# A change to a kernel

A Trainium2 kernel in Tile for eight cores. Each change is traced through the code before it is run; then its result is given, and at the end why.

## The inputs

From the reference program:

~~~python
D_MODEL = 1024
BATCH = 1
SEQ = 1024
DEPTH = 1
MIX_WIDTH = D_MODEL
POOL_CH = D_MODEL // 4
POOL_GROUPS = 4
POOL_GROUP_DIM = POOL_CH // POOL_GROUPS
POOL_WINDOWS = (2, 4, 8, 16)
CONV_CH = D_MODEL // 4
DW_CONV_LEN = 31
MEM_TOKENS = 256
MEM_HEADS = 4
MEM_CH = D_MODEL // 2
MEM_HEAD_DIM = MEM_CH // MEM_HEADS
IN_PROJ_WIDTH = POOL_CH + 2 * CONV_CH + MEM_CH
N_EXPERTS = 64
TOP_K = 8
EXPERT_DIM = D_MODEL // 4
SHARED_DIM = D_MODEL // 4
ROUTED_SCALE = 2.5
MOE_BLOCK = 128
LN_EPS = 1e-5
DEEPNORM_ALPHA = float((2 * DEPTH) ** 0.25)
DEEPNORM_BETA = float((8 * DEPTH) ** -0.25)
kernel_name = "hymba_pool_conformer_memattn_moe_deepnorm"
_drawn_inputs = setup_float32
def setup_float32(seed: int = 0) -> dict:
    key = jax.random.key(0)
    ks = jax.random.split(key, 26)
    f32 = jnp.float32
    nrm = lambda k, shape, scale: jax.random.normal(k, shape, f32) * scale
    L = DEPTH
    return {
        "x": nrm(ks[0], (BATCH, SEQ, D_MODEL), 1.0),
        "mem": nrm(ks[1], (BATCH, MEM_TOKENS, D_MODEL), 1.0),
        "w_in": nrm(ks[2], (L, D_MODEL, IN_PROJ_WIDTH), D_MODEL ** -0.5),
        "w_pool": nrm(ks[3], (L, POOL_GROUPS, POOL_GROUP_DIM, POOL_GROUP_DIM), POOL_GROUP_DIM ** -0.5),
        "pool_scale": 1.0 + nrm(ks[4], (L, POOL_CH), 0.02),
        "w_dw": nrm(ks[5], (L, DW_CONV_LEN, CONV_CH), DW_CONV_LEN ** -0.5),
        "b_dw": nrm(ks[6], (L, CONV_CH), 0.02),
        "conv_norm_g": 1.0 + nrm(ks[7], (L, CONV_CH), 0.02),
        "conv_norm_b": nrm(ks[8], (L, CONV_CH), 0.02),
        "w_kv": nrm(ks[9], (L, D_MODEL, 2 * MEM_CH), D_MODEL ** -0.5),
        "w_out": nrm(ks[10], (L, MIX_WIDTH, D_MODEL), MIX_WIDTH ** -0.5 * DEEPNORM_BETA),
        "ln1_g": 1.0 + nrm(ks[11], (L, D_MODEL), 0.02),
        "ln1_b": nrm(ks[12], (L, D_MODEL), 0.02),
        "w_router": nrm(ks[13], (L, D_MODEL, N_EXPERTS), D_MODEL ** -0.5),
        "router_bias": nrm(ks[14], (L, N_EXPERTS), 0.01),
        "w_gate": nrm(ks[15], (L, N_EXPERTS, D_MODEL, EXPERT_DIM), D_MODEL ** -0.5),
        "w_up": nrm(ks[16], (L, N_EXPERTS, D_MODEL, EXPERT_DIM), D_MODEL ** -0.5),
        "w_down": nrm(ks[17], (L, N_EXPERTS, EXPERT_DIM, D_MODEL), EXPERT_DIM ** -0.5 * DEEPNORM_BETA),
        "w_gate_sh": nrm(ks[18], (L, D_MODEL, SHARED_DIM), D_MODEL ** -0.5),
        "w_up_sh": nrm(ks[19], (L, D_MODEL, SHARED_DIM), D_MODEL ** -0.5),
        "w_down_sh": nrm(ks[20], (L, SHARED_DIM, D_MODEL), SHARED_DIM ** -0.5 * DEEPNORM_BETA),
        "ln2_g": 1.0 + nrm(ks[21], (L, D_MODEL), 0.02),
        "ln2_b": nrm(ks[22], (L, D_MODEL), 0.02),
        "mem_norm_g": 1.0 + nrm(ks[23], (D_MODEL,), 0.02),
        "mem_norm_b": nrm(ks[24], (D_MODEL,), 0.02),
    }
def setup_float32(seed=0):
    import zlib
    import numpy as np
    out = dict(_drawn_inputs(seed))
    spreads = {}
    factors = {'pool_scale': 10.256,
     'b_dw': 3.132,
     'conv_norm_g': 12.042,
     'conv_norm_b': 11.91,
     'ln2_g': 20.662,
     'ln2_b': 21.341,
     'mem_norm_g': 8.0,
     'mem_norm_b': 10.68}
    for name, (base, spread) in spreads.items():
        noise = np.random.default_rng([zlib.crc32(name.encode()), seed]).standard_normal(out[name].shape)
        drawn = base * np.exp(spread * noise) if base else spread * noise
        out[name] = __import__('jax').numpy.asarray(drawn.astype(out[name].dtype))
    for name, factor in factors.items():
        out[name] = (out[name] * factor).astype(out[name].dtype)
    return out
def setup_inputs():
    return {k: jnp.asarray(v).astype(jnp.bfloat16) for k, v in setup_float32(0).items()}
~~~

## The kernel

This version passes the check below. Parts that the changes do not touch are left out, as marked.

~~~python
import numpy as np
import ml_dtypes
import concourse.bass as bass
from concourse import mybir
from concourse.libnrt import PhysicalAddress, get_dma_mask_from_physical, logical_to_physical_core_id
F32 = mybir.dt.float32
F16 = mybir.dt.float16
BF = mybir.dt.bfloat16
U32 = mybir.dt.uint32
I32 = mybir.dt.int32
ALU = mybir.AluOpType
ACTF = mybir.ActivationFunctionType
AX = mybir.AxisListType
ALL8 = ("core_a", "core_b", "hbm")
GROUPS = [list(range(8))]
ALPHA = float(2 ** 0.25)
EPS = 1e-5
CAP = 128
NX = 8
NL = 2
NP = 8 + NX + NL
def input_shard_spec():
    return {"w_kv": (None, None, ALL8)}
def _consts():
    c16 = np.zeros((128, 736), np.float16)
    c16[:, 0:128] = np.eye(128)
    c16[:, 128:256] = np.arange(CAP)[None, :] + 1
    c16[:, 320:448] = CAP
    c16[0:64, 448:512] = np.triu(np.ones((64, 64)), 1)
    c16[0:64, 512] = np.arange(64)
    c16[:, 513] = 1.0
    c16[:, 520:528] = np.arange(8)[None, :] * 128 + np.arange(128)[:, None] + 1
    c16[:, 528:535] = (np.arange(7)[None, :] + 1) * CAP
    c16[:, 544:672] = np.triu(np.ones((128, 128)))
    e = np.arange(64)
    c16[0:64, 515] = e % 8
    c16[0:64, 672:736] = (e[:, None] // 8 == e[None, :] // 8) & (e[:, None] < e[None, :])
    p16 = np.zeros((8, 128, 1032), np.float16)
    p32 = np.zeros((8, 128, 16), np.float32)
    for c in range(8):
        t0 = 128 * c
        for g, w in enumerate((2, 4, 8, 16)):
            lo = w // 2
            hi = w - 1 - lo
            for t in range(128):
                a, b = max(t0 + t - lo, 0), min(t0 + t + hi + 1, 1024)
                for s in range(a, b):
                    v = 1.0 / (b - a) - (1.0 if s == t0 + t else 0.0)
                    r = s - t0
                    if 0 <= r < 128:
                        p16[c, r, g * 128 + t] = v
                    elif r < 0:
                        p16[c, r + 16, 520 + g * 128 + t] = v
                    else:
                        p16[c, r - 128 + 16, 520 + g * 128 + t] = v
        for j in range(8):
            p16[c, 8 * c + j, 512 + j] = 1.0
        p32[c, 0:64, 12] = e // 8 == c
        p32[c, :, 10] = 0.0 if c == 0 else 1.0
        p32[c, :, 11] = 0.0 if c == 7 else 1.0
        p32[c, :, 1:9] = 8 * np.arange(8)[None, :] + c
        p32[c, :, 9] = 1024 + np.arange(128) + 1
# ... lines 63 to 66 left out
def kernel(tc, ins, outs):
# ... lines 68 to 70 left out
    V, S, G, T, SP = nc.vector, nc.scalar, nc.gpsimd, nc.tensor, nc.sync
# ... lines 72 to 79 left out
    with ExitStack() as es:
        dram = es.enter_context(tc.tile_pool(name="dram", bufs=1, space=bass.MemoryType.DRAM))
# ... lines 82 to 86 left out
        def PT(shape, dt=F16):
            return pt.tile(shape, dt, name="t", tag="t")
        def PM(shape, dt=F32):
            return pm.tile(shape, dt, name="m", tag="m")
        def PA(shape, dt=F32):
            return pa.tile(shape, dt, name="a", tag="a")
        def keep(n, cols=512):
            w = PM([128, 512])
            for _ in range(n):
                T.matmul(w[:, 0:cols], ibf, wd_s[:, 0, 0:cols], start=True, stop=True)
        xall = dram.tile([1024, 1024], F16, name="xall")
        part = dram.tile([1152, 1024], BF, name="part")
        aid = cp.tile([128, 2, 128], F16, name="aid")
        c16 = cp.tile([128, 736], F16, name="c16")
        cbf = cp.tile([128, 256], BF, name="cbf")
        p16 = cp.tile([128, 1032], F16, name="p16")
        own = cp.tile([64, 8], F16, name="own")
        p32 = cp.tile([128, 16], F32, name="p32")
        x1 = cp.tile([128, 1024], F16, name="x1")
        pw = cp.tile([128, 4], F32, name="pw")
        wg_e = wp.tile([128, 8, 8, 512], BF, name="wg_e")
        wd_e = wp.tile([128, 8, 2, 1024], BF, name="wd_e")
        wg_s = wp.tile([128, 8, 512], BF, name="wg_s")
        wd_s = wp.tile([128, 2, 1024], BF, name="wd_s")
        hTs = cp.tile([128, 2, 128], F16, name="hTs")
        ln2g = cp.tile([128, 1024], BF, name="ln2g")
        ln2b = cp.tile([128, 1024], BF, name="ln2b")
        ident = c16[:, 0:128]
        iota1 = c16[:, 128:256]
        ibf = cbf[:, 0:128]
        onesbf = cbf[:, 128:256]
        zero = wg_e[:, 4, 0:2, :].rearrange("p k c -> p (k c)")
        V.memset(zero[:], 0.0)
        V.memset(pw[:], -0.5)
        def rstd_of(dst, var_ap, n):
            G.tensor_tensor(dst, var_ap, pw[:, 0:n], ALU.pow)
        with tc.sbuf_pool(name="ap", bufs=1) as ap:
            win = ap.tile([128, 8, 1280], BF, name="win")
            diag = wg_e[:, 6:8].rearrange("p e k c -> p (e k c)")[:, 0:7936].rearrange("p (a k c) -> p a k c", a=2, k=31)
            vecs = ap.tile([2, 128], BF, name="vecs")
            vT = ap.tile([128, 2], BF, name="vT")
            kvg = wd_e[:, 6:8].rearrange("p e t c -> p (e t c)").bitcast(F16).rearrange("p (r f) -> p r f", r=8)
            kvs = ap.tile([128, 512], F16, name="kvs")
            mstk = ExitStack()
            m1 = mstk.enter_context(tc.sbuf_pool(name="m1", bufs=1))
            mem_sb = m1.tile([128, 2, 1024], BF, name="mem_sb")
            wkv = m1.tile([128, 8, 128], BF, name="wkv")
            x_sb = ap.tile([128, 1024], BF, name="x_sb")
            xh = ap.tile([32, 1024], BF, name="xh")
            wout = ap.tile([128, 8, 1024], BF, name="wout")
            wdw = ap.tile([31, 256], BF, name="wdw")
            bdw = ap.tile([1, 256], BF, name="bdw")
            cng = ap.tile([128, 256], BF, name="cng")
            cnb = ap.tile([128, 256], BF, name="cnb")
            wpl = ap.tile([128, 2, 128], BF, name="wpl")
            ln1g = ap.tile([128, 1024], BF, name="ln1g")
            ln1b = ap.tile([128, 1024], BF, name="ln1b")
            wr = ap.tile([128, 8, 64], BF, name="wr")
            rb = ap.tile([128, 64], BF, name="rb")
            V.memset(vecs[:], 0.0)
            rows = wg_e[0:1, 5, :, :].rearrange("p k c -> p (k c)").rearrange("p (i f) -> p i f", i=4)
            gbm = ap.tile([128, 2, 8], BF, name="gbm")
# ... lines 149 to 154 left out
            depth = [3]
            def paced(out_, in_, probe):
                if len(landed) >= depth[0]:
                    SP.reg_load(thr, landed[-depth[0]])
                SP.dma_start(out=out_, in_=in_)
                landed.append(probe.bitcast(I32))
            def load_expert(ev, wgt, wdt, which=(0, 1, 2), eng=None):
                for i in which:
                    dst = wdt if i == 2 else wgt[:, :, i * 256:(i + 1) * 256]
                    src = (wgd, wud, wdd)[i][:, bass.ds(ev, 1), :, :].rearrange("p o k c -> p (o k) c")
                    if eng is not None:
                        eng.dma_start(out=dst, in_=src)
                        landed.append(dst[0:1, 0, 0:2].bitcast(I32))
                        continue
                    for q in range(4):
                        if i == 2:
                            sl = (slice(None), slice(q // 2, q // 2 + 1), slice(512 * (q % 2), 512 * (q % 2) + 512))
                        else:
                            sl = (slice(None), slice(2 * q, 2 * q + 2), slice(None))
                        paced(dst[sl], src[sl], dst[sl][0:1, 0, 0:2])
            def zeros(i):
                n = 2 if i < 4 else 1
                SP.dma_start(out=part[256 * i:256 * i + 128 * n, :].rearrange("(a p) f -> p a f", p=128),
                             in_=zero[:].unsqueeze(1).to_broadcast([128, n, 1024]))
                pass
# ... lines 180 to 198 left out
            SP.dma_start(out=bdw[:], in_=ins["b_dw"][0:1, :])
            def load_wout(c):
                paced(wout[:, 2 * c:2 * c + 2, :], wout_v[:, 2 * c:2 * c + 2, :], wout[0:1, 2 * c, 0:2])
            def load_wpl(g):
                r0 = 64 * (g % 2)
                SP.dma_start(out=wpl[r0:r0 + 64, g // 2, r0:r0 + 64], in_=ins["w_pool"][0, g])
# ... lines 205 to 217 left out
            zeros(0)
            for i, nm in enumerate(("ln1_g", "ln1_b", "ln2_g", "ln2_b")):
                SP.dma_start(out=rows[:, i, :], in_=ins[nm][0:1, :])
                if i == 1:
# ... lines 222 to 233 left out
            ET = mybir.EngineType
            pe_order = ExitStack()
            pe_order.enter_context(tc.manual_schedule(engines={ET.PE}))
            memT = m1.tile([128, 8, 256], BF, name="memT")
            prod = m1.tile([128, 8, 128], F32, name="prod")
            gwh = m1.tile([128, 8, 128], F16, name="gwh")
            gwl = m1.tile([128, 8, 128], F16, name="gwl")
            for q in range(2):
                ps = PT([128, 4, 256], BF)
                for k in range(4):
                    for t in range(2):
                        T.transpose(ps[:, k, 128 * t:128 * t + 128],
                                    mem_sb[:, t, :].rearrange("p (d k) -> p k d", k=8)[:, 4 * q + k, :], ibf)
                S.copy(memT[:, 4 * q:4 * q + 4, :], ps[:])
            for q, E_ in enumerate((V, G)):
                qs = slice(4 * q, 4 * q + 4)
                E_.tensor_tensor(prod[:, qs, :], wkv[:, qs, :], gbm[:, 0, qs].unsqueeze(2).to_broadcast([128, 4, 128]), ALU.mult)
                E_.tensor_copy(gwh[:, qs, :], prod[:, qs, :])
                E_.tensor_tensor(gwl[:, qs, :], prod[:, qs, :], gwh[:, qs, :], ALU.subtract)
            stm = m1.tile([128, 2, 2, 6], F32, name="stm")
            mvm = m1.tile([128, 2, 4], F32, name="mvm")
            dgm = m1.tile([128, 4, 128], F32, name="dgm")
            onef = m1.tile([128, 128], F32, name="onef")
            idf = m1.tile([128, 128], F32, name="idf")
            G.tensor_copy(onef[:], onesbf)
            G.tensor_copy(idf[:], ibf)
            for t in range(2):
                for n in range(2):
# ... lines 262 to 269 left out
            for ct in range(2):
                T.transpose(wps[:, ct, 0:31], wdw[:, ct * 128:(ct + 1) * 128], ibf[0:31, 0:31])
            wdT = ap.tile([128, 2, 32], F32, name="wdT")
            V.tensor_scalar(wdT[:, :, 0:31], wps[:, :, 0:31], 0.5, None, ALU.mult)
            xT = ap.tile([128, 8, 160], BF, name="xT")
            xhT = ap.tile([128, 8, 32], BF, name="xhT")
            ps = PT([128, 8, 128], BF)
            for k in range(8):
                T.transpose(ps[:, k, :], x_sb[:, k * 128:(k + 1) * 128], ibf)
            S.copy(xT[:, :, 16:144], ps[:])
            cb = PM([128, 2])
            kvp = PM([128, 256])
            st = PA([128, 512])
            for k in range(8):
# ... lines 284 to 292 left out
            for i in range(4):
                T.matmul(st[:, i * 128:(i + 1) * 128], onef[:], dgm[:, i, :], start=True, stop=True)
            ps = PT([128, 8, 32], BF)
            for k in range(8):
                T.transpose(ps[:, k, :], xh[:, k * 128:(k + 1) * 128], ibf[0:32, 0:32])
            t0 = m1.tile([128, 256], F32, name="t0")
            t1 = prod[:, 0:2, :].rearrange("p a b -> p (a b)")
            cbs = ap.tile([128, 2], F32, name="cbs")
# ... lines 301 to 316 left out
            a2 = astk.enter_context(tc.sbuf_pool(name="a2", bufs=1, reuse_waits="tile"))
            def taps(ct):
                for k in range(31):
                    if k % 5 in (0, 2):
                        S.activation(diag[:, ct, k, :], ibf, ACTF.Copy, scale=wdT[:, ct, k:k + 1])
                    elif k % 10 == 4:
                        G.tensor_scalar(diag[:, ct, k, :], ibf, wdT[:, ct, k:k + 1], None, ALU.mult)
                    else:
                        V.tensor_scalar(diag[:, ct, k, :], ibf, wdT[:, ct, k:k + 1], None, ALU.mult)
            glu = ap.tile([128, 2, 160], F16, name="glu")
            for ct in range(2):
                va = PM([128, 160])
                vg = PM([128, 160])
                for k in range(8):
                    T.matmul(vg[:], win[:, k, 512 + ct * 128:640 + ct * 128], xT[:, k, :], start=(k == 0), stop=(k == 7))
                for k in range(8):
                    T.matmul(va[:], win[:, k, 256 + ct * 128:384 + ct * 128], xT[:, k, :], start=(k == 0), stop=(k == 7))
                th = ap.tile([128, 160], F32, name="th", tag="th", bufs=2)
# ... lines 335 to 337 left out
            taps(1)
            qps = PM([128, 4, 128])
            for h in range(4):
                for k in range(8):
                    T.matmul(qps[:, h, :], win[:, k, 768 + h * 128:896 + h * 128], xT[:, k, 16:144], start=(k == 0), stop=(k == 7))
            qh = ap.tile([128, 4, 128], F16, name="qh")
            ql = ap.tile([128, 4, 128], F16, name="ql")
            S.copy(qh[:], qps[:])
            V.tensor_tensor(ql[:], qps[:], qh[:], ALU.subtract)
            uo = ap.tile([128, 256], F16, name="uo")
            uh = ap.tile([32, 256], F16, name="uh")
            up = PM([128, 256])
            for k in range(8):
                T.matmul(up[:], xT[:, k, 16:144], win[:, k, 0:256], start=(k == 0), stop=(k == 7))
            S.copy(uo[:], up[:])
            up2 = PM([32, 256])
            for k in range(8):
                T.matmul(up2[:], xhT[:, k, :], win[:, k, 0:256], start=(k == 0), stop=(k == 7))
# ... lines 356 to 361 left out
            vps = PT([128, 2], BF)
            T.transpose(vps[:], vecs[:], ibf[0:2, 0:2])
            V.tensor_copy(vT[:], vps[:])
            vsb = a2.tile([128, 4, 2, 128], F16, name="vsb")
            nm = ap.tile([128, 4], F32, name="nm")
            den = ap.tile([128, 4], F32, name="den")
            rden = ap.tile([128, 4], F32, name="rden")
            pe = a2.tile([128, 4, 256], F32, name="pe")
            pn = a2.tile([128, 4, 256], F16, name="pn")
            pTs = a2.tile([128, 4, 2, 128], F16, name="pTs")
            mxT = ap.tile([128, 8, 128], F16, name="mxT")
            sc_ = 128.0 ** -0.5
            def scores(hp):
                sp_ = PM([128, 2, 256])
                for hh in range(2):
                    h = 2 * hp + hh
                    o = sp_[:, hh, :]
                    T.matmul(o, qh[:, h, :], kvg[:, h, 0:256], start=True, stop=False)
                    T.matmul(o, qh[:, h, :], kvg[:, h, 256:512], start=False, stop=False)
                    T.matmul(o, ql[:, h, :], kvg[:, h, 0:256], start=False, stop=True)
                V.tensor_reduce(nm[:, 2 * hp:2 * hp + 2], sp_[:], AX.X, ALU.max)
                V.tensor_scalar(nm[:, 2 * hp:2 * hp + 2], nm[:, 2 * hp:2 * hp + 2], -sc_, None, ALU.mult)
# ... lines 384 to 390 left out
            def ln_stats(src_list, name):
                st6 = ap.tile([128, len(src_list), 6], F32, name="st6" + name)
                mv = ap.tile([128, 4], F32, name="mv" + name)
                for i, s_ in enumerate(src_list):
                    V.bn_stats(st6[:, i, :], s_)
                V.bn_aggr(mv[:, 0:2], st6[:].rearrange("p a b -> p (a b)"))
                V.tensor_scalar(mv[:, 2:3], mv[:, 1:2], EPS, None, ALU.add)
                rstd_of(mv[:, 3:4], mv[:, 2:3], 1)
                return mv
# ... lines 400 to 402 left out
            for ct in range(2):
                o = cv[:, ct * 128:(ct + 1) * 128]
                T.matmul(o, onesbf[0:1, :], bdw[:, ct * 128:(ct + 1) * 128], start=True, stop=False)
                for k in range(31):
                    T.matmul(o, glu[:, ct, k + 1:k + 129], diag[:, ct, k, :], start=False, stop=(k == 30))
# ... lines 408 to 414 left out
            yl = a2.tile([128, 256], F32, name="yl")
            V.scalar_tensor_tensor(yl[:], cv[:], mv[:, 0:1], cng[:], ALU.subtract, ALU.mult)
            V.scalar_tensor_tensor(yl[:], yl[:], mv[:, 3:4], cnb[:], ALU.mult, ALU.add)
            yth = a2.tile([128, 256], F32, name="yth")
            S.activation(yth[:], yl[:], ACTF.Tanh, scale=0.5)
            yc = ap.tile([128, 256], F16, name="yc")
            V.scalar_tensor_tensor(yc[:], yth[:], 1.0, yl[:], ALU.add, ALU.mult)
            for hp in range(2):
# ... lines 423 to 426 left out
                S.copy(pTs[:, 2 * hp:2 * hp + 2], ps[:].rearrange("p (h t) d -> p h t d", h=2))
            dps = PM([128, 4, 128])
            for g in range(4):
                c0 = (g // 2) * 128
                T.matmul(dps[:, g, :], uo[:, c0:c0 + 128], p16[:, g * 128:(g + 1) * 128], start=True, stop=False)
                T.matmul(dps[:, g, :], uh[:, c0:c0 + 128], p16[0:32, 520 + g * 128:648 + g * 128], start=False, stop=True)
            dT = ap.tile([128, 2, 128], F16, name="dT")
            for g in range(4):
# ... lines 435 to 437 left out
            for n in range(2):
                for i in range(2):
                    T.matmul(mp[n][:], aid[:, i, :], x_sb[:, n * 512:(n + 1) * 512], start=(i == 0), stop=False)
            ops = PM([128, 4, 128])
            for h in range(4):
                for t in range(2):
                    T.matmul(ops[:, h, :], vsb[:, h, t, :], pTs[:, h, t, :], start=(t == 0), stop=(t == 1))
            yp = PM([128, 2, 128])
            for c in range(2):
                T.matmul(yp[:, c, :], wpl[:, c, :], dT[:, c, :], start=True, stop=True)
            for c in range(2):
                V.tensor_scalar(mxT[:, c, :], yp[:, c, :], vT[:, c:c + 1], None, ALU.mult)
            S.copy(mxT[:, 4:6, :], ops[:, 0:2, :])
            V.tensor_copy(mxT[:, 6:8, :], ops[:, 2:4, :])
            for i, t_ in enumerate((ln1g, ln1b)):
                for n in range(2):
                    bps = PM([128, 512])
                    T.matmul(bps[:], onesbf[0:1, :], rows[:, i, n * 512:(n + 1) * 512], start=True, stop=True)
                    S.copy(t_[:, n * 512:(n + 1) * 512], bps[:])
            def project(cs):
                for c in cs:
                    for n in range(2):
                        T.matmul(mp[n][:], mxT[:, c, :], wout[:, c, n * 512:(n + 1) * 512], start=False, stop=False)
# ... lines 461 to 466 left out
            for n in range(2):
                for c in (2, 3):
                    T.matmul(mp[n][:], mxT[:, c, :], wout[:, c, n * 512:(n + 1) * 512], start=False, stop=(c == 3))
            for i, t_ in enumerate((ln2g, ln2b)):
                for n in range(2):
                    bps = PM([128, 512])
                    T.matmul(bps[:], onesbf[0:1, :], rows[:, 2 + i, n * 512:(n + 1) * 512], start=True, stop=True)
                    S.copy(t_[:, n * 512:(n + 1) * 512], bps[:])
            keep(8)
            r1 = a2.tile([128, 1024], F32, name="r1")
            rb2 = a2.tile([128, 64], F32, name="rb2")
# ... lines 478 to 482 left out
            gTa = cp.tile([64, 8, 386], F16, name="gTa")
            with tc.collective(replica_groups=GROUPS, shared_outs=[xall[:], gTa[:]], sems=3) as cc:
# ... lines 485 to 492 left out
                for n in range(2):
                    ps = PT([128, 4, 128])
                    for k in range(4):
                        T.transpose(ps[:, k, :], x1[:].rearrange("p (d k) -> p k d", k=8)[:, 4 * n + k, :], ident)
                    (S.copy if n == 0 else V.tensor_copy)(x1T[:, 4 * n:4 * n + 4, :], ps[:])
                lg = PM([128, 64])
                for k in range(8):
                    T.matmul(lg[:], x1T[:, k, :], wr[:, k, :], start=(k == 0), stop=(k == 7))
                rt = a2.tile([128, 6, 64], F32, name="rt")
                rs_ = a2.tile([128, 12], F32, name="rs_")
                gt = a2.tile([128, 64], F16, name="gt")
                mk = a2.tile([128, 64], F16, name="mk")
# ... lines 505 to 515 left out
                snd = a2.tile([64, 386], F16, name="snd")
                mps = PT([64, 128])
                T.transpose(mps[:], mk[:], ident)
                pfx = PM([64, 128])
                T.matmul(pfx[:], mk[:], c16[:, 544:672], start=True, stop=True)
                gps = PT([64, 128])
                T.transpose(gps[:], gt[:], ident)
# ... lines 523 to 527 left out
                G.memset(snd[:, 385:386], 0.0)
                gu = PM([128, 512])
                for k in range(8):
                    T.matmul(gu[:], x1T[:, k, :], wg_s[:, k, :], start=(k == 0), stop=(k == 7))
                sgs = a2.tile([128, 256], F32, name="sgs")
                hs = a2.tile([128, 256], F16, name="hs")
# ... lines 534 to 551 left out
        rec = [rp.tile([128, 8, 512], BF, name="rec%d" % n) for n in range(2)]
        fst = ExitStack()
        with ExitStack() as bs:
# ... lines 555 to 557 left out
            b6 = bs.enter_context(tc.sbuf_pool(name="b6", bufs=6, reuse_waits="tile"))
            b4 = bs.enter_context(tc.sbuf_pool(name="b4", bufs=4, reuse_waits="tile"))
            cc = fst.enter_context(tc.collective(replica_groups=GROUPS, shared_outs=[rec[0][:], rec[1][:]], sems=2))
            off = bp.tile([64, 2, 8], F32, name="off")
            selo = bp.tile([64, 8, NP], F16, name="selo")
            sel = bp.tile([64, NP], F16, name="sel")
            Psel = bp.tile([128, 8, NP], F32, name="Psel")
            TG = bp.tile([128, 8, NP, 2], F16, name="TG")
            ejs = bp.tile([1, NX + NL + 1], I32, name="ejs")
            def selo_of(lo, hi):
                n = hi - lo
                V.tensor_tensor(selo[:, :, lo:hi], off[:, 1, :].unsqueeze(2).to_broadcast([64, 8, n]),
                                sel[:, lo:hi].unsqueeze(1).to_broadcast([64, 8, n]), ALU.mult)
            def tables(lo, hi):
                n = hi - lo
                psl = PM([128, 8, 2, n])
                for tt in range(8):
                    T.matmul(psl[:, tt, 0, :], gTa[:, tt, 128:256], sel[:, lo:hi], start=True, stop=False)
                    T.matmul(psl[:, tt, 0, :], gTa[:, tt, 256:384], selo[:, tt, lo:hi], start=False, stop=True)
                    T.matmul(psl[:, tt, 1, :], gTa[:, tt, 0:128], sel[:, lo:hi], start=True, stop=True)
                return psl
            def onehot(i):
                R = b2.tile([128, 8, CAP], F16, name="R")
                for tt in range(8):
                    V.tensor_scalar(R[:, tt, :], iota1, Psel[:, tt, i:i + 1], None, ALU.is_equal)
                return R
            def index(i, R, pre=False):
                tb = PM([CAP, 2])
                wk = PM([128, 512]) if i in (0, 1) else None
                for tt in range(8):
                    if wk is not None and (i, tt) != (0, 0):
                        T.matmul(wk[:, 0:128], ibf, wd_s[:, 0, 0:128], start=True, stop=True)
                    T.matmul(tb[:], R[:, tt, :], TG[:, tt, i, :], start=(tt == 0), stop=(tt == 7))
                gi = b6.tile([CAP, 1], U32, name="gi")
                si = b6.tile([CAP, 1], U32, name="si")
                zf = b6.tile([CAP, 2], F32, name="zf")
                V.tensor_scalar(gi[:], tb[:, 0:1], -1.0, 0.0, ALU.add, ALU.max)
                V.tensor_scalar(zf[:, 0:1], tb[:, 0:1], 0.0, p32[:, 9:10], ALU.is_equal, ALU.mult)
                V.scalar_tensor_tensor(si[:], tb[:, 0:1], -1.0, zf[:, 0:1], ALU.add, ALU.add)
                V.tensor_copy(zf[:, 1:2], tb[:, 1:2])
                xg = bp.tile([CAP, 1024], F16, name="xgp") if pre else b4.tile([CAP, 1024], F16, name="xg")
                if pre:
                    return xg, si, zf, gi
                fetch(xg, gi)
                return xg, si, zf, gi
            def fetch(xg, gi):
                G.indirect_dma_start(out=xg[:], out_offset=None, in_=xall[:, :],
                                     in_offset=bass.IndirectOffsetOnAxis(ap=gi[:, 0:1], axis=0))
            ers = {}
            def weights(i):
                if i < 8:
                    return wg_e[:, i], wd_e[:, i]
                if i >= 8 + NX:
                    er = ers[i]
                    return (wg_e[:, bass.ds(er, 1), :, :].rearrange("p o k c -> p (o k) c"),
                            wd_e[:, bass.ds(er, 1), :, :].rearrange("p o k c -> p (o k) c"))
                wgt = b2.tile([128, 8, 512], BF, name="wgx")
                wdt = b2.tile([128, 2, 1024], BF, name="wdx")
                load_expert(SP.value_load(ejs[0:1, i - 8:i - 7], min_val=0, max_val=63), wgt, wdt[:])
                return wgt[:], wdt[:]
            def xpose(xg, pieces=1):
                ps = PT([128, 8, CAP])
                for k in range(8):
                    T.transpose(ps[:, k, :], xg[:, k * 128:(k + 1) * 128], ident)
                xgT = b2.tile([128, 8, CAP], F16, name="xgT")
                n = 8 // pieces
                for k in range(0, 8, n):
                    S.copy(xgT[:, k:k + n, :], ps[:, k:k + n, :])
                return xgT
            def hidden_t(xgT, wg):
                H = PM([128, 512])
                for k in range(8):
                    T.matmul(H[:], xgT[:, k, :], wg[:, k, :], start=(k == 0), stop=(k == 7))
                sg = b2.tile([128, 2, CAP], F32, name="sg")
                sgv = sg[:].rearrange("p a b -> p (a b)")
                S.activation(sgv, H[:, 0:256], ACTF.Silu)
                hh = b2.tile([128, 256], F16, name="hh")
                V.tensor_tensor(hh[:], sgv, H[:, 256:512], ALU.mult)
                return hh
            def flip(hh):
                ps = PT([128, 2, 128])
                for t in range(2):
                    T.transpose(ps[:, t, :], hh[:, t * 128:(t + 1) * 128], ident)
                hT = b2.tile([128, 2, CAP], F16, name="hTf")
                S.copy(hT[:], ps[:])
                return hT
            def hidden(xgT, wg):
                gp = PM([128, 2, CAP])
                up = PM([128, 2, CAP])
                for j in range(2):
                    for k in range(8):
                        T.matmul(gp[:, j, :], wg[:, k, j * 128:(j + 1) * 128], xgT[:, k, :], start=(k == 0), stop=(k == 7))
                sg = b2.tile([128, 2, CAP], F32, name="sg")
                S.activation(sg[:], gp[:], ACTF.Silu)
                for j in range(2):
                    for k in range(8):
                        T.matmul(up[:, j, :], wg[:, k, 256 + j * 128:384 + j * 128], xgT[:, k, :], start=(k == 0), stop=(k == 7))
                hT = b2.tile([128, 2, CAP], BF, name="hT")
                V.tensor_tensor(hT[:], sg[:], up[:], ALU.mult)
                return hT
            def down(hT, wd, zf, si, psum=None):
                y = b3.tile([CAP, 1024], BF, name="y")
                for n in range(2):
                    yp = (psum or PA)([CAP, 512])
                    for t in range(2):
                        T.matmul(yp[:], hT[:, t, :], wd[:, t, n * 512:(n + 1) * 512], start=(t == 0), stop=(t == 1))
                    if n == 0:
                        V.tensor_scalar(y[:, 0:512], yp[:], zf[:, 1:2], None, ALU.mult)
                    else:
                        S.activation(y[:, 512:1024], yp[:], ACTF.Copy, scale=zf[:, 1:2])
                G.indirect_dma_start(out=part[:, :], out_offset=bass.IndirectOffsetOnAxis(ap=si[:, 0:1], axis=0),
                                     in_=y[:], in_offset=None, compute_op=ALU.add)
            def extras():
                cnt = bp.tile([64, 8], F32, name="cnt")
                kk = bp.tile([64, 8], F32, name="kk")
                xe = bp.tile([64, 2], F16, name="xe")
                NT = NX + NL
                V.tensor_copy(cnt[:, 0:1], off[:, 0, 7:8])
                V.tensor_scalar(kk[:, 0:7], c16[0:64, 528:535], cnt[:, 0:1], 0.0, ALU.is_lt, ALU.add, accum_out=cnt[:, 1:2])
                V.tensor_copy(xe[:, 0:1], cnt[:, 1:2])
                V.tensor_tensor(cnt[:, 7:8], cnt[:, 1:2], p32[0:64, 12:13], ALU.mult)
                yield
                slp = PM([64, 1])
                T.matmul(slp[:], c16[0:64, 672:736], xe[:, 0:1], start=True, stop=True)
                V.tensor_copy(cnt[:, 2:3], slp[:])
                V.tensor_scalar(cnt[:, 4:5], cnt[:, 2:3], -1.0, float(NL), ALU.mult, ALU.add)
                V.tensor_scalar(cnt[:, 4:5], cnt[:, 4:5], 0.0, cnt[:, 1:2], ALU.max, ALU.min)
                V.tensor_tensor(cnt[:, 5:6], cnt[:, 1:2], cnt[:, 4:5], ALU.subtract)
                V.tensor_copy(xe[:, 1:2], cnt[:, 5:6])
                yield
                stp = PM([64, 1])
                T.matmul(stp[:], c16[0:64, 448:512], xe[:, 1:2], start=True, stop=True)
                V.tensor_copy(cnt[:, 6:7], stp[:])
                dj = bp.tile([64, NT], F32, name="dj")
                aj = bp.tile([64, NT], F32, name="aj")
                b1 = bp.tile([64, NT], F16, name="b1")
                V.tensor_scalar(dj[:, 0:NX], p32[0:64, 1:1 + NX], cnt[:, 6:7], None, ALU.subtract)
                V.tensor_scalar(dj[:, NX:NT], c16[0:64, 128:128 + NL], -1.0, cnt[:, 2:3], ALU.add, ALU.subtract)
                V.tensor_scalar(aj[:], dj[:], 0.0, None, ALU.is_ge)
                V.scalar_tensor_tensor(sel[:, 8:8 + NX], dj[:, 0:NX], cnt[:, 5:6], aj[:, 0:NX], ALU.is_lt, ALU.mult)
                V.scalar_tensor_tensor(sel[:, 8 + NX:NP], dj[:, NX:NT], cnt[:, 7:8], aj[:, NX:NT], ALU.is_lt, ALU.mult)
                V.tensor_scalar(dj[:, 0:NX], dj[:, 0:NX], cnt[:, 4:5], None, ALU.add)
                V.scalar_tensor_tensor(b1[:], dj[:], 1.0, sel[:, 8:NP], ALU.add, ALU.mult)
                yield
                bjp = PM([128, 2 * NT + 1])
                T.matmul(bjp[:, 0:NT], c16[0:64, 320:448], b1[:], start=True, stop=True)
                T.matmul(bjp[0:1, NT:NT + NX], c16[0:64, 512:513], sel[:, 8:8 + NX], start=True, stop=True)
                T.matmul(bjp[0:1, NT + NX:2 * NT], c16[0:64, 515:516], sel[:, 8 + NX:NP], start=True, stop=True)
                T.matmul(bjp[0:1, 2 * NT:2 * NT + 1], c16[0:64, 513:514], xe[:, 1:2], start=True, stop=True)
                bjs = bp.tile([128, NT], F32, name="bjs")
                V.tensor_copy(ejs[:], bjp[0:1, NT:2 * NT + 1])
                V.tensor_copy(bjs[:], bjp[:, 0:NT])
                selo_of(8, NP)
                yield
                psl = tables(8, NP)
                V.tensor_tensor(Psel[:, :, 8:NP], psl[:, :, 0, :], bjs[:].unsqueeze(1).to_broadcast([128, 8, NT]), ALU.subtract)
                V.tensor_copy(TG[:, :, 8:NP, 1], psl[:, :, 1, :])
                yield
            with tc.manual_schedule(engines={ET.PE, ET.Pool, ET.DVE, ET.Activation, ET.SP}):
                order = [*range(8), 16, 17, 8, 9, 10]
                NF = len(order) - 1
                V.tensor_copy(sel[:, 0:8], own[0:64, :])
                V.tensor_copy(TG[:, :, :, 0], c16[:, 520:528].unsqueeze(2).to_broadcast([128, 8, NP]))
                V.tensor_tensor_scan(off[:, 0, :], gTa[:, :, 384], gTa[:, :, 384], 0.0, ALU.add, ALU.max)
                V.tensor_tensor(off[:, 1, :], off[:, 0, :], gTa[:, :, 384], ALU.subtract)
                selo_of(0, 8)
                psl = tables(0, 8)
                V.tensor_copy(Psel[:, :, 0:8], psl[:, :, 0, :])
                V.tensor_copy(TG[:, :, 0:8, 1], psl[:, :, 1, :])
                tabs = [index(0, onehot(0))]
                R = onehot(1)
                SP.reg_load(thr, R[0:1, 3, 0:2].bitcast(I32))
                landed.clear()
                depth[0] = 6
                load_expert(pid * 8 + 2, wg_e[:, 2], wd_e[:, 2], (2,))
                for e in range(3, 8):
                    load_expert(pid * 8 + e, wg_e[:, e], wd_e[:, e])
                tabs.append(index(1, R))
                R = onehot(2)
                keep(2)
                xT_ = xpose(tabs[0][0], 2)
                keep(2)
                tabs.append(index(2, R))
                ex = extras()
                held = None
                for i in range(NF):
                    wg, wd = weights(order[i])
                    new = [order[p] for p in range(i + 3, min(i + 4, NF))]
                    R = [onehot(p) for p in new]
                    late = order[i] >= 8 + NX
                    h = (hidden_t if late else hidden)(xT_, wg)
                    if held:
                        held[0] = flip(held[0])
                    if i == 5:
                        ers = {q: T.value_load(ejs[0:1, q - 8:q - 7], min_val=0, max_val=7) for q in (16, 17)}
                    xT_ = xpose(tabs[i + 1][0]) if i + 1 < NF else None
                    for p, R_ in zip(new, R):
                        tabs.append(index(p, R_))
                    if held:
                        down(*held)
                    held = [h, wd, tabs[i][2], tabs[i][1]] if late else None
                    if i == NF - 1:
                        f = [PA([128, 512]), PA([128, 512])]
                        for i_ in range(2):
                            T.matmul(f[0][:], aid[:, i_, :], x1[:, 0:512], start=(i_ == 0), stop=False)
                        down(h, wd, tabs[i][2], tabs[i][1], PM)
                    elif not late:
                        down(h, wd, tabs[i][2], tabs[i][1])
                    if i < 5:
                        next(ex)
                tabs.append(index(10, onehot(10), True))
                for n in range(2):
                    ns = slice(n * 512, (n + 1) * 512)
                    for i in range(2 * (1 - n), 2):
                        T.matmul(f[n][:], aid[:, i, :], x1[:, ns], start=(i == 0), stop=False)
                    for t in range(2):
                        T.matmul(f[n][:], hTs[:, t, :], wd_s[:, t, ns], start=False, stop=False)
            nxr = nc.values_load(ejs[0:1, NX + NL:NX + NL + 1], min_val=0, max_val=64)
            def more(j):
                if j >= NX:
                    return
                with tc.If(nxr > 8 * j):
                    landed.clear()
                    xg, si, zf, gi = tabs[NF] if j == 2 else index(8 + j, onehot(8 + j))
                    if j == 2:
                        fetch(xg, gi)
                    wg, wd = weights(8 + j)
                    down(hidden(xpose(xg), wg), wd, zf, si, PM)
                    more(j + 1)
            more(2)
        with tc.sbuf_pool(name="fp", bufs=1) as fp:
            warm = PM([128, 512])
            for i in range(11):
                T.matmul(warm[:], ibf, wd_s[:, 0, 0:512], start=True, stop=True)
            inc = [cc.remote_dma_broadcast_einops(rec[n][:], part[0:1024, n * 512:(n + 1) * 512], remote_sem=cc.sems[n],
                                                  rearrange="R (S p) f -> S p R f") for n in range(2)]
            for n in range(2):
                cc.wait_inc(cc.sems[n], inc[n], acquire=[rec[n][:]])
            fst.close()
            oall = [fp.tile([128, 8, 512], BF, name="oall%d" % n) for n in range(2)]
            fin = ExitStack()
            cc = fin.enter_context(tc.collective(replica_groups=GROUPS, shared_outs=[oall[0][:], oall[1][:]], sems=2))
            st6 = fp.tile([128, 2, 6], F32, name="st6f")
            mv = fp.tile([128, 4], F32, name="mvf")
            r2 = fp.tile([128, 1024], F32, name="r2")
            ob = fp.tile([128, 1024], BF, name="ob")
            for n in range(2):
                ns = slice(n * 512, (n + 1) * 512)
                for r in range(8):
                    T.matmul(f[n][:], ibf, rec[n][:, r, :], start=False, stop=(r == 7))
                V.bn_stats(st6[:, n, :], f[n][:])
            V.bn_aggr(mv[:, 0:2], st6[:].rearrange("p a b -> p (a b)"))
            V.tensor_scalar(mv[:, 2:3], mv[:, 1:2], EPS, None, ALU.add)
            rstd_of(mv[:, 3:4], mv[:, 2:3], 1)
            for n in range(2):
                ns = slice(n * 512, (n + 1) * 512)
# ... lines 814 to 832 left out
~~~

## The check

Each version is built for the chip and then run in the instruction-level simulator with its race detector on. The run must end, and the outputs must be finite and agree with the reference within bounds. A version can fail by a data race, a semaphore race, a deadlock, NaN or inf, wrong values, a read of memory that it has not written, or a refusal by the build. The simulator fills memory that was never written with NaN and refuses most reads of bytes that still belong to an earlier tile. Tile gives a tile its slot at its first write; tiles of one tag take their slots in the order in which the code first writes them, while other ready work may be reordered; a deadlock over slots is found when the kernel is built.

## Change 1, to the kernel above

~~~diff
--- before.py
+++ after.py
@@ -16,8 +16,9 @@
 ALPHA = float(2 ** 0.25)
 EPS = 1e-5
 CAP = 128
-NX = 8
-NL = 2
+NX = 7
+NL = 4
+NU = 1
 NP = 8 + NX + NL
 def input_shard_spec():
     return {"w_kv": (None, None, ALL8)}
@@ -624,10 +625,12 @@
                 for k in range(0, 8, n):
                     S.copy(xgT[:, k:k + n, :], ps[:, k:k + n, :])
                 return xgT
-            def hidden_t(xgT, wg):
+            def hidden_t(xgT, wg, mid=None):
                 H = PM([128, 512])
                 for k in range(8):
                     T.matmul(H[:], xgT[:, k, :], wg[:, k, :], start=(k == 0), stop=(k == 7))
+                    if mid and k == 3:
+                        down(*mid)
                 sg = b2.tile([128, 2, CAP], F32, name="sg")
                 sgv = sg[:].rearrange("p a b -> p (a b)")
                 S.activation(sgv, H[:, 0:256], ACTF.Silu)
@@ -641,7 +644,7 @@
                 hT = b2.tile([128, 2, CAP], F16, name="hTf")
                 S.copy(hT[:], ps[:])
                 return hT
-            def hidden(xgT, wg):
+            def hidden(xgT, wg, mid=None):
                 gp = PM([128, 2, CAP])
                 up = PM([128, 2, CAP])
                 for j in range(2):
@@ -649,6 +652,8 @@
                         T.matmul(gp[:, j, :], wg[:, k, j * 128:(j + 1) * 128], xgT[:, k, :], start=(k == 0), stop=(k == 7))
                 sg = b2.tile([128, 2, CAP], F32, name="sg")
                 S.activation(sg[:], gp[:], ACTF.Silu)
+                if mid:
+                    down(*mid)
                 for j in range(2):
                     for k in range(8):
                         T.matmul(up[:, j, :], wg[:, k, 256 + j * 128:384 + j * 128], xgT[:, k, :], start=(k == 0), stop=(k == 7))
@@ -714,7 +719,7 @@
                 V.tensor_copy(TG[:, :, 8:NP, 1], psl[:, :, 1, :])
                 yield
             with tc.manual_schedule(engines={ET.PE, ET.Pool, ET.DVE, ET.Activation, ET.SP}):
-                order = [*range(8), 16, 17, 8, 9, 10]
+                order = [*range(8), *range(8 + NX, NP), *range(8, 9 + NU)]
                 NF = len(order) - 1
                 V.tensor_copy(sel[:, 0:8], own[0:64, :])
                 V.tensor_copy(TG[:, :, :, 0], c16[:, 520:528].unsqueeze(2).to_broadcast([128, 8, NP]))
@@ -745,17 +750,17 @@
                     new = [order[p] for p in range(i + 3, min(i + 4, NF))]
                     R = [onehot(p) for p in new]
                     late = order[i] >= 8 + NX
-                    h = (hidden_t if late else hidden)(xT_, wg)
-                    if held:
-                        held[0] = flip(held[0])
+                    h = (hidden_t if late else hidden)(xT_, wg, held)
                     if i == 5:
-                        ers = {q: T.value_load(ejs[0:1, q - 8:q - 7], min_val=0, max_val=7) for q in (16, 17)}
+                        ers = {q: T.value_load(ejs[0:1, q - 8:q - 7], min_val=0, max_val=7) for q in range(8 + NX, NP)}
+                    if i == 7:
+                        wk = PM([128, 16])
+                        for q_, w_ in enumerate(weights(8 + NX)):
+                            T.matmul(wk[:, 8 * q_:8 * q_ + 8], ibf, w_[:, 0, 0:8], start=True, stop=True)
                     xT_ = xpose(tabs[i + 1][0]) if i + 1 < NF else None
                     for p, R_ in zip(new, R):
                         tabs.append(index(p, R_))
-                    if held:
-                        down(*held)
-                    held = [h, wd, tabs[i][2], tabs[i][1]] if late else None
+                    held = (flip(h), wd, tabs[i][2], tabs[i][1]) if late else None
                     if i == NF - 1:
                         f = [PA([128, 512]), PA([128, 512])]
                         for i_ in range(2):
@@ -765,7 +770,7 @@
                         down(h, wd, tabs[i][2], tabs[i][1])
                     if i < 5:
                         next(ex)
-                tabs.append(index(10, onehot(10), True))
+                tabs.append(index(order[NF], onehot(order[NF]), True))
                 for n in range(2):
                     ns = slice(n * 512, (n + 1) * 512)
                     for i in range(2 * (1 - n), 2):
@@ -778,13 +783,13 @@
                     return
                 with tc.If(nxr > 8 * j):
                     landed.clear()
-                    xg, si, zf, gi = tabs[NF] if j == 2 else index(8 + j, onehot(8 + j))
-                    if j == 2:
+                    xg, si, zf, gi = tabs[NF] if j == NU else index(8 + j, onehot(8 + j))
+                    if j == NU:
                         fetch(xg, gi)
                     wg, wd = weights(8 + j)
                     down(hidden(xpose(xg), wg), wd, zf, si, PM)
                     more(j + 1)
-            more(2)
+            more(NU)
         with tc.sbuf_pool(name="fp", bufs=1) as fp:
             warm = PM([128, 512])
             for i in range(11):
~~~

### Trace

1. Hunks, in order.
   - Constants: `NX` 8→7, `NL` 2→4, `NU = 1`, so `NP` 18→19. This touches widths in `selo`, `sel`, `Psel`, `TG`, `ejs`, `bjp`, `psl`, `dj`, `aj`, `b1`, `bjs`.
   - `hidden_t` gains `mid`, and `down(*mid)` runs after k == 3 (PA tiles, `y`, scatter into `part`).
   - `hidden` gains `mid`, run after the Silu and before the `up` matmuls.
   - `order` is now built from the constants.
   - Main loop: `held` goes into the hidden call; `ers` has four keys; a new `wk` PM tile at i == 7 takes two tiny matmuls; `flip(h)` moves into the same trip.
   - The tail `index` uses `order[NF]`; `more` keys on `NU` and starts at 1.

2. Order. `range(8 + NX, NP)` is 15..18 and `range(8, 9 + NU)` is 8, 9. So order = 0..7, 15, 16, 17, 18, 8, 9: 14 entries, NF = 13, trips 0..12. `tabs` starts with entries 0, 1, 2. Trip i appends position i+3 while it is below 13, so trip 9 appends position 12 (id 8). The tail appends id 9, giving `tabs[13]` = `tabs[NF]`. In `more(1)`, `j == NU` picks `tabs[NF]` with `weights(9)`: ids match. j then runs to 6, id 14 < 15, so every `weights(8 + j)` takes the b2 load path.

3. `ejs` layout. NT = 11, and `ejs` is 12 wide. `bjp[0:1, NT:NT + NX]` is columns 11..17, the local ids are 18..21, the remaining count is 22; `ejs[:]` copies 11..22. So ejs 0..6 are extra ids, 7..10 local ids, 11 the count. `ers` reads q-8 = 7..10 for q = 15..18, and `nxr` reads index NX+NL = 11. All agree. `bjp` is 23 fp32 wide and `psl` 8·2·11 = 176 fp32 = 704 bytes, each inside one 2 KiB bank.

4. Constant tables. `p32[0:64, 1:1 + NX]` is columns 1..7, written as `8 * np.arange(8) + c` in 1..8. `c16[0:64, 128:128 + NL]` is 1..4, which the -1 turns to 0..3. Both were already filled.

5. Do four local slots and the extras still cover each block once? `cnt[:, 4:5]` = clamp(4 − prefix, 0, extras). Local slots satisfy 0 ≤ j − prefix < extras with j < 4, which is exactly that many. For the extras, `dj` has `cnt[:, 4:5]` added, so block numbers continue after the local ones. Example: prefix 3, extras 2: one local block (j = 3, dj = 0, offset 128), the remaining one has b1 = 2, offset 256. Correct.

6. Is seven extra slots per core enough? There are 56 extra slots. An expert has at most 7 extra blocks, and 8192 assignments in all. Eight experts at 1024 give 56 before local slots; many experts at 129 give at most 63, spread over cores that each absorb 4 (up to 32). The bound holds.

7. When are the new ids ready? `next(ex)` runs in trips 0..4, and the fifth step writes `Psel[:, :, 8:NP]`. The first such one-hot is id 15, in trip 5 (position 8). `ejs` is written in the fourth step, trip 3; `ers` loads in trip 5. The new use in trip 7, `weights(8 + NX)`, needs `ers[15]`: present.

8. The trip 7 matmuls. `w_[:, 0, 0:8]` is a BF moving operand at a dynamic expert, with `ibf` stationary and output columns 0..7 then 8..15 of an fp32 PM tile. Is the data written? The index is bounded 0..7; by trip 7 all eight experts' loads precede in program order, and nothing later writes `wg_e` or `wd_e`, so Tile's read-after-write order suffices. Each group is one start/stop matmul; the second `start` clears bits over a finished group, which harms nothing. `wk` has no reader, as in `keep`, so its slot is released after the PE write.

9. `down` inside an open group. In trip 9 `H` has k = 0..3 accumulated when `yp` matmuls with `start=True` run. The Trainium skill's PSUM page says `first_mm` clears bits of the output's bank and quadrants only. `yp` is a PA tile, `H` a PM tile; two live tiles do not share a bank. `H` keeps its bits.

10. Could the in-order streams block? Trip 9, PE: H k0..3, yp0, yp1, H k4..7. DVE: one-hot, y first half, `hh`, index operations. Activation: y second half, Silu, xpose copy, flip copy. yp0 needs only `hTf` from trip 8; the evacuations need yp, the `zf` written earlier and a free `y` slot. In `hidden` at trip 12: gp, Silu, yp pair, copies, up, product. Activation's Silu waits on gp only; no engine waits on anything behind itself. The moved `flip(h)` on PE sits after xpose and index, and waits for `hh`, which DVE performs before index's operations, while the index matmuls need only the earlier one-hot. No cycle.

11. PA slots at the end. Trip 12 runs `down(*held)` on PA before `f` is requested; those tiles are evacuated by DVE and Activation. Then `f[0]` is written, and `down(..., PM)` and `more` use PM. `f[1]` is first written in the tail, with no PA tile in between.

12. Is any late result dropped or doubled? Late trips are 8..11; their `down` runs in trips 9, 10, 11 and 12. Trip 12 has id 8, not late, so `held` ends None and its own `down` runs once. Tuple order is (hT, wd, zf, si), from `tabs[i][2]` and `tabs[i][1]`, matching `down(hT, wd, zf, si)`.

13. Slot lifetimes. `si` and `zf` of position i live until trip i+1's hidden call, before index i+4 is made; b6 has six slots and the replaced one is i−2. `xg` in b4: index i+3 replaces i−1, already transposed. `hTf` is consumed in the next trip before another is written. `wgx` first appears in trip 12, once, then in `more` from id 9.

14. Empty slots. With `sel` zero, `tb` = 0, `gi` clamps to 0, `si` = 1024 + p inside `part`'s 1152 rows, and the gate is 0. Unused fixed slots add zeros to dump rows. Growth of the tables is about a hundred bytes per partition. The pools' buffer counts pt, pm, pa are left out; no demand beyond the old simultaneous gp/up/PA use arises.

15. Weighing. No fault was found. The riskiest access is the scatter path's `yp` group inside open `H`, closed by `yp = (psum or PA)([CAP, 512])`, a different bank; next is the dynamic read in trip 7, closed by `ers` being set at `i == 5`. Four PE register values instead of two is a small residual. The forecast is a pass.

Verdict before the run: it passes the check (chance of passing: 84 in 100).

### Result

The version passed the check.

## Why change 1 passed

A near version deadlocked:

~~~text
concourse.bass_interp.DeadlockException: Deadlock detected!
Tile gi_2508 (needed by I-2489, BassTileConditionalBlock from kernel.py::784) is waiting for a slot of tag 'gi' (without tag= or offset=, a tile's tag is its name) of pool 'b6' (bufs=6); only 1 of that tag's slots is held (by gi_2366), but this control-flow block can't start until as many are free as its body uses.
If the tiles on a line above must be live at the same time, raise bufs= for their tag or give some of them another tag.
Core 0 deadlocked waiting for tile slot gi_2508 (space=SB, bytes=4096, tag=Some("gi_b6_923")) in instruction I-2489
~~~

From that version to this one:

~~~diff
--- before.py
+++ after.py
@@ -17,5 +17,5 @@
 EPS = 1e-5
 CAP = 128
-NX = 8
+NX = 7
 NL = 4
 NU = 1
~~~

The place most likely to break is the nest `more(NU)` against pool `b6`, which has `bufs=6`. The last tile set, `tabs.append(index(order[NF], onehot(order[NF]), True))`, is made before the `tc.If`. Its `gi` is written before that `If` and read inside it, by `fetch(xg, gi)`, and its slot is still held when the nested `If` of j = 2 is to start.

With `NX = 7`, the first `If` takes `tabs[NF]` at j = 1, and the nested levels j = 2..6 call `index` five times. Five new `gi` tiles plus one held make six, which fits.

With `NX = 8` and `NU = 1`, levels j = 2..7 make six calls, and 6 + 1 = 7. The message says this: `gi_2508` waits for a slot of tag 'gi', "only 1 of that tag's slots is held (by gi_2366)", yet the block "can't start until as many are free as its body uses". By the code `gi_2366` is the tile of `tabs[NF]`, since every other `gi` made before the first `If` has its fetch before that `If` too. The only differing line is `NX = 7`. The rule comes from the message.

The kernel before the change had `NX = 8` with `more(2)`: levels 3..7, again five calls plus one held. Starting at 1 added a level, and `NX = 7` took one away.

On a chip. No chip run of this version is shown, and a pass in the simulator leaves that open.

The trace in hindsight. The forecast was right, but the deciding risk was not examined. Step 2 counted "j runs to 6" and step 13 named b6, yet no step compared the five `gi` tiles made inside the `If`, plus the one held, with six slots.

Step 13's lifetimes are right: in six slots, index i+4 takes the place of position i−2. They cover the main loop alone, not the tiles made inside the `If`.

Step 14's "no demand beyond the old" for pt, pm and pa rested on left-out lines; the pass settles that doubt for the build. The pass also settles the open `H` group of step 9 and the moved `flip` of step 10 in the simulator.

To carry over. When a change alters how many levels a conditional nest has, count for the block of each level the slots of each tag that it uses (one for each tile that it or a level nested in it reads or writes, up to `bufs`), add the slots still held from before it by tiles that it does not use, and compare with `bufs`. A tag with no slot held from before may have more tiles in the block than slots: the version that passed writes five `xg` tiles of `b4` there, with `bufs=4`.
